# A change to a kernel

A Trainium2 kernel in raw Bass. Each change is traced through the code before it is run; then its result is given, and at the end why.

## The inputs

From the reference program:

~~~python
D_MODEL = 1024
BATCH = 1
SEQ = 512
DEPTH = 4
N_MIXERS = 3
N_MLA_LAYERS = (DEPTH + 2) // 3
N_SWA_LAYERS = (DEPTH + 1) // 3
N_FOX_LAYERS = DEPTH // 3
BLOCK = 128
NEG_INF = -1e30
RMS_EPS = 1e-6
LN_EPS = 1e-5
DEEPNORM_ALPHA = (2 * DEPTH) ** 0.25
DEEPNORM_BETA = (8 * DEPTH) ** -0.25
MLA_HEADS = 16
MLA_NOPE_DIM = 64
MLA_ROPE_DIM = 32
MLA_V_DIM = 64
MLA_Q_RANK = 384
MLA_KV_RANK = 256
ROPE_THETA = 10000.0
MLA_WIDTH = MLA_HEADS * MLA_V_DIM
MLA_IN = MLA_Q_RANK + MLA_KV_RANK + MLA_ROPE_DIM + MLA_WIDTH
SWA_Q_HEADS = 16
SWA_KV_HEADS = 4
SWA_GROUP = SWA_Q_HEADS // SWA_KV_HEADS
SWA_HEAD_DIM = 64
WINDOW = 128
SWA_WIDTH = SWA_Q_HEADS * SWA_HEAD_DIM
SWA_KV_WIDTH = SWA_KV_HEADS * SWA_HEAD_DIM
SWA_IN = 2 * SWA_WIDTH + 2 * SWA_KV_WIDTH
FOX_HEADS = 16
FOX_HEAD_DIM = 64
FOX_WIDTH = FOX_HEADS * FOX_HEAD_DIM
FOX_IN = 4 * FOX_WIDTH + FOX_HEADS
DEPTH_2 = 1
HEAD_DIM = 64
MIX_WIDTH = D_MODEL
GROUP_WIDTH = MIX_WIDTH // 4
CONV_WIDTH = 3
IDX_HEADS = 8
def setup_inputs(seed=0):
    out = dict(first_inputs(seed))
    for name, value in second_inputs(seed + 1).items():
        if name != "x":
            out[name + "_2"] = value
    return out
def setup_inputs(seed=0):
    import zlib
    import numpy as np
    out = dict(_drawn_inputs(seed))
    spreads = {}
    factors = {'mla_q_norm': 8.0, 'mla_kv_norm': 8.0, 'swa_sinks': 7.72, 'g_ple_2': 23.548}
    for name, (base, spread) in spreads.items():
        noise = np.random.default_rng([zlib.crc32(name.encode()), seed]).standard_normal(out[name].shape)
        drawn = base * np.exp(spread * noise) if base else spread * noise
        out[name] = jnp.asarray(drawn.astype(out[name].dtype))
    for name, factor in factors.items():
        out[name] = (out[name] * factor).astype(out[name].dtype)
    return out
~~~

## The kernel

This version passes the check below. Parts that the changes do not touch are left out, as marked.

~~~python
from contextlib import ExitStack
import numpy as np
import concourse.bass as bass
from concourse import mybir
F32 = mybir.dt.float32
F32R = mybir.dt.float32r
I32 = mybir.dt.int32
ALU = mybir.AluOpType
ACT = mybir.ActivationFunctionType
P = 128
S = 512
T = S // P
D = 1024
KD = D // P
# ... lines 15 to 28 left out
D_FF = 2816
KF = D_FF // P
KF_A = 16
# ... lines 32 to 37 left out
RING = 4
RAW = 3
LEAD = 3
UNIT = 1024
CAUSAL_KEYS = [128, 256, 384, 512]
WINDOW_KEYS = [128, 256, 256, 256]
VF_PARTS = [(0, 3), (3, 6), (6, 8)]
# ... lines 45 to 50 stand in the diff
def plan_units(w):
    units = []
    def tile(name, src, c0, n=P):
        units.append((name, KD, n, [(None, 0, n, reads(src, c0, c0 + n))], 0))
    def values(src, c0):
        for half in range(2):
            units.append(("v", KD // 2, 256, [(None, 0, 256, reads(src[half * 512:(half + 1) * 512, :], c0, c0 + 256))], 0))
    def rows(name, src, n, first=0):
        for k in range(first, first + n):
            units.append((name, 1, D, [(0, 0, D, src[k * P:(k + 1) * P, :])], 0))
    def mla(j):
# ... lines 62 to 99 left out
        rows("out", w["mla_w_out"][j], KD)
    mla(0)
# ... lines 102 to 110 stand in the diff
        tile("gate", swa, D + 512 + i * P)
    rows("out", w["swa_w_out"][0], KD)
    fox = w["fox_w_in"][0]
    for k0, k1 in VF_PARTS:
        units.append(("vf", k1 - k0, 256 + HEADS, [(None, 0, 256, reads(fox[k0 * P:k1 * P, :], 2 * D, 2 * D + 256)),
# ... lines 116 to 131 left out
    cq, iq, ik, iw, dq = 1024, 1792, 2304, 2368, 2376
# ... lines 133 to 136 left out
        tile("iq", w_in, iq + i * P)
    for c in range(2):
        for part in range(3):
# ... lines 140 to 155 left out
    for lo, hi in ((0, KF_A), (KF_A, KF)):
        for m in range(lo, hi):
            tile("ff_gate", w["w_gate_up_2"][0], m * P)
            tile("ff_up", w["w_gate_up_2"][0], D_FF + m * P)
# ... lines 160 to 163 left out
def build(nc, w, consts, out):
    units = plan_units(w)
    ctx = ExitStack()
    with ctx:
# ... lines 168 to 172 left out
        OTh, OTl = sb("OTh", [P, KD, S], F32R), sb("OTl", [P, KD, S], F32R)
        QKh, QKl = sb("QKh", [P, 8, S], F32R), sb("QKl", [P, 8, S], F32R)
        AB = sb("AB", [P, 8192])
        x_tok = AB[:, 0:T * D].rearrange("p (t n) -> p t n", t=T)
        V = sb("V", [P, T, 256])
        VV = [V, sb("V_odd", [P, T, 256])]
        G = sb("G", [P, 8, S])
        PB = AB[:, T * D:8192]
# ... lines 181 to 205 left out
        banks = ctx.enter_context(nc.psum_tensor("banks", [P, 8, S], F32))
        bank = [banks[:, i, :] for i in range(8)]
# ... lines 208 to 214 left out
        vec = [PB[:, 0:1024], PB[:, 1024:2048]]
        YT = PB[:, 2048:3072]
        HT = [YT, PB[:, 3072:4096]]
# ... lines 218 to 224 left out
        grp = sem("grp")
        bank_free = [sem("bank_free0"), sem("bank_free1")]
        g_hi = sem("g_hi")
# ... lines 228 to 235 left out
        y_done = sem("y_done")
        y_sum = sem("y_sum")
        y3 = sem("y3")
        x_new = sem("x_new")
        dev_done = sem("dev_done")
        src_done = sem("src_done")
        xt_done = sem("xt_done")
        xt_hi, xt_lo = sem("xt_hi"), sem("xt_lo")
# ... lines 244 to 247 left out
        win_in, tri_in, pool_in, p_in, rel_in, onehot_in, rel_dma = (
            sem(n) for n in ("win_in", "tri_in", "pool_in", "p_in", "rel_in", "onehot_in", "rel_dma"))
# ... lines 250 to 291 left out
        place = {}
        slot_at, raw_at, fix_at, n_fix = [0] * RAW, [], [], 0
        for u, unit in enumerate(units):
# ... lines 295 to 298 left out
        def view(t, u, ring):
            _, nk, ncol, _, _ = units[u]
# ... lines 301 to 385 left out
        def _(pe):
# ... lines 387 to 391 left out
            def unit(name):
                assert units[c.u][0] == name, (name, units[c.u][0])
                pe.wait_ge(lo_done, c.u + 1)
                h, l = view(w_hi, c.u, RING), view(w_lo, c.u, RING)
                c.u += 1
                return h, l
# ... lines 398 to 413 left out
            opened = []
            def columns(part, lo, hi, first, last):
                h, l, o, n0 = part
                nk, m = h.shape[1], h.shape[2]
                for k in range(nk):
                    mm = three(o[0:m, lo - n0:hi - n0], h[:, k, :], l[:, k, :], XTh[:, k, lo:hi], XTl[:, k, lo:hi],
                               first and k == 0, last and k == nk - 1)
                    if last and k < nk - 1:
                        weave()
                return mm
            def tile(name, n0=0):
                if opened:
                    part, done = opened.pop(0)
                    assert part[3] == n0
                    mm = columns(part, n0, done, False, True)
                else:
                    h, l = unit(name)
                    mm = columns((h, l, begin(), n0), n0, S, True, True)
# ... lines 432 to 455 stand in the diff
                tile(name)
                for h in heads:
                    ready[c.head + h] = c.g
            def pair_values(p):
                values()
                ready_pv[c.pair + p] = c.g
            def values(head=0):
                parts = [unit("v"), unit("v")]
                for half in range(2):
                    o = begin()
                    for t in (2 * half, 2 * half + 1):
                        ts = slice(t * P, (t + 1) * P)
                        for k in range(KD):
# ... lines 469 to 475 left out
            def attention(heads, between=None):
# ... lines 477 to 493 left out
                def turn(i):
                    hd, a = heads[i], a0 + i
                    pe.wait_ge(p_done, a + 1)
                    for j in (0, 1, 3, 2):
                        if j != 3 and a:
                            pe.wait_ge(t_free, 3 * (a - 1) + j + 1)
                        for t in hd.tiles(j):
                            col = hd.at[t] + j * P - ((t + 1) * P - hd.keys[t])
                            o = (hd.pn[1] if j == 3 else 0) + (t - j) * P
                            mm = nc.tensor.transpose(bank[PT_BANK[j]][:, o:o + P], SB[a % 2][:, col:col + P], ident[:, :])
                        if j != 1:
                            mm.then_inc(t_done, 1)
# ... lines 506 to 527 left out
            def pair_attention(pairs, fill, ahead):
                a0, n_pairs = c.pair, len(pairs)
                t_first = [c.tch + 2 * len(pairs[0].t_chunks) * i for i in range(n_pairs)]
                def scores(i, ch):
# ... lines 532 to 553 left out
                    for t in pr.s_chunks[ch]:
                        ts, ks, cols = at(t)
                        if pr.aug:
                            rows, r0, _ = pr.aug
# ... lines 558 to 569 left out
                def turn(i, x, ch):
                    if i < 0 or ch >= len(pairs[i].t_chunks):
                        return
                    pr, a = pairs[i], a0 + i
                    pe.wait_ge(pnorm, 2 * a + x + 1)
                    if c.tch >= 2:
                        pe.wait_ge(pt_free, c.tch - 1)
                    o = 0
                    for j in pr.t_chunks[ch]:
                        for t in pr.tiles(j):
                            col = pr.at[t] + j * P - ((t + 1) * P - pr.keys[t])
                            mm = nc.tensor.transpose(bank[4 + c.tch % 2][:, o:o + P], SBP[a % 2][x][:, col:col + P], ident[:, :])
                            o += P
                    mm.then_inc(pt_done, 1)
                    c.tch += 1
# ... lines 585 to 640 left out
            def row_step(k, t, src, part, first, last):
                for half in range(2):
                    ah, al = src(k, slice(t * P, (t + 1) * P))
                    hs = slice(half * S, (half + 1) * S)
                    mm = three(bank[2 * t + half][:, :], ah, al, part[0][:, 0, hs], part[1][:, 0, hs], first, last)
# ... lines 646 to 651 left out
            def out_ahead(name, src, k, chunk_at=None):
                pe.wait_ge(ps_free, c.sch)
                if chunk_at:
                    groups_stored(pe, chunk_at(k))
                else:
                    pe.wait_ge(po_lo, c.pair + k + 1)
                begun.append(unit(name))
# ... lines 659 to 665 stand in the diff
                held = RING if last else 0
                for k in range(n - held):
                    ahead = k < len(begun)
                    if chunk_at:
                        groups_stored(pe, chunk_at(k))
                    elif paired:
                        pe.wait_ge(po_lo, c.pair - KD + k + 1)
                    part = begun[k] if ahead else unit(name)
                    for t in range(T):
# ... lines 675 to 680 left out
                        mm = row_step(k, t, src, part, k == 0 and (first or t == T - 1), False)
                    gone.append(mid(mm))
                if not last:
                    return
                begun.clear()
                if chunk_at:
                    groups_stored(pe, chunk_at(n - 1))
                elif paired:
# ... lines 689 to 714 stand in the diff
                    pe.wait_ge(src_done, c.src + 1)
                    c.src += 1
                else:
                    pe.wait_ge(*ready)
                for half in range(2):
                    for i in range(4):
                        ch = 4 * half + i
                        mm = nc.tensor.transpose(bank[2 * t + half][:, i * P:(i + 1) * P],
                                                 src(t)[:, ch * P:(ch + 1) * P], ident[:, :])
                    mm.then_inc(xt_done, 1)
                    c.xt += 1
            def of(*tiles):
                return lambda k, ts: (tiles[0][:, k, ts], tiles[1][:, k, ts])
            def mla(j):
# ... lines 729 to 817 left out
                        query(i + 3)
# ... lines 819 to 833 stand in the diff
            pe.wait_ge(pool_cst, 2)
            for n in range(2):
# ... lines 836 to 847 stand in the diff
                elif pos == 2 and -1 <= i < 7:
                    tile("gate")
            pair_attention(swa_pairs(), fill, lambda k: out_ahead("out", of(OTh, OTl), k))
            vf = []
            def value_part(o, t, n):
                ts = slice(t * P, (t + 1) * P)
                k0, k1 = VF_PARTS[n]
                for k in range(k0, k1):
                    mm = three(o[:, 0:256 + HEADS], XTh[:, k, ts], XTl[:, k, ts], vf[n][0][:, k - k0, :], vf[n][1][:, k - k0, :],
                               k == 0, k == KD - 1)
                return mm
            def value_rows(t, at):
                place[c.g] = at
                o = begin()
# ... lines 862 to 871 stand in the diff
                    for x in range(2):
# ... lines 873 to 879 stand in the diff
            released()
            ready_pv[c.pair] = c.g
            def fill(i, pos):
# ... lines 883 to 902 left out
                    tile("gate")
# ... lines 904 to 923 stand in the diff
                keys = CAUSAL_KEYS[t]
# ... lines 925 to 929 left out
                for half in range(2):
                    for p, (qp, kp) in enumerate(((QKh, QKh), (QKh, QKl), (QKl, QKh))):
# ... lines 932 to 962 left out
            def src(k, ts):
                return OTh[:, OUT_ORDER[k], ts], OTl[:, OUT_ORDER[k], ts]
            def chunk_at(k):
# ... lines 966 to 989 stand in the diff
            for cc in range(2):
                place[c.g] = cc
                o = begin()
                pe.wait_ge(p_in, 16)
# ... lines 994 to 1001 stand in the diff
                gone.append(mid(row_step(k, ROWS[3], src, ple[k], k == 0, False)))
            for k in range(4, KD - 2):
                part = unit("ple_gate")
                for t in range(T):
                    mm = row_step(k, t, src, part, False, False)
                gone.append(mid(mm))
            parts = []
            def project(t):
                pe.wait_ge(ple_sg, t + 1)
                for i in range(2):
                    mm = row_step(i, t, of(QKh, QKl), parts[2 + i], i == 0, i == 1)
                mm.then_inc(y_done, 1)
                c.tile += 1
            for t in range(T):
# ... lines 1016 to 1021 left out
                mm.then_inc(y_done, 1)
# ... lines 1023 to 1029 left out
        def _(sp):
            sp.dma_start(ident[:, :], consts["ident"]).then_inc(ident_in, 16)
            for t in range(T):
                sp.dma_start(x_tok[:, t, :], w["x"][0, t * P:(t + 1) * P, :]).then_inc(x_in[t], 16)
# ... lines 1034 to 1038 left out
            for u in range(NU):
                if u >= RAW:
                    sp.wait_ge(lo_done, u - RAW + 1)
                if u == conv0:
                    sp.wait_ge(rel_dma, 16 * 8)
                    sp.wait_ge(xt_lo, mark["mixed"])
# ... lines 1045 to 1056 left out
            for t in range(T):
                sp.wait_ge(fin, t + 1)
                sp.dma_start(out[0, t * P:(t + 1) * P, :], x_tok[:, t, :]).then_inc(out_done, 16)
            sp.wait_ge(out_done, 16 * T)
        @block.scalar
        def _(act):
# ... lines 1063 to 1072 left out
            def early():
                split(c.u + LEAD)
                c.early = True
            def advance(n=1):
                for _ in range(n):
                    if not c.early:
                        split(c.u + LEAD)
                    c.early = False
                    c.u += 1
# ... lines 1082 to 1086 left out
            def group():
                act.wait_ge(grp, c.g + 1)
                c.g += 1
                return bank[place.get(c.g - 1, PROJ + (c.g - 1) % 2)]
            def stored(ins):
                ins.then_inc(bank_free[(c.g - 1) % 2], 1)
            def hi(dst, src, scale=1.0):
                nc.scalar.activation(dst, src, ACT.Copy, scale=scale).then_inc(g_hi, 1)
                c.hi += 1
            def pair(slot):
# ... lines 1097 to 1123 left out
            def attention(heads, between=None):
# ... lines 1125 to 1136 left out
                def turned(i):
# ... lines 1138 to 1166 left out
            def pair_attention(pairs, fill):
                a0, n_pairs = c.pair, len(pairs)
                def exps(i, x):
# ... lines 1170 to 1172 left out
                    b, n0 = a % 2, 4 * x
# ... lines 1174 to 1182 left out
                def norm(i, x):
                    if not 0 <= i < n_pairs or pairs[i].gate is not None:
                        return
                    pr, b = pairs[i], (a0 + i) % 2
                    c.inv += 1
                    act.wait_ge(pinv, c.inv)
                    for t in range(T):
                        sc = pr.score(b, x, t)
                        ins = nc.scalar.activation(sc, sc, ACT.Copy, scale=ri[:, b, 4 * x + t:4 * x + t + 1])
                    ins.then_inc(pnorm, 1)
                def turned(i):
# ... lines 1194 to 1241 left out
            def spill(t):
                act.dma_start(x_spill[t], x_tok[:, t, :]).then_inc(x_out, 16)
                c.spill += 1
            def reload(src):
                if c.spill:
                    act.wait_ge(x_out, 16 * c.spill)
                for t in ROWS:
                    act.dma_start(x_tok[:, t, :], src(t)).then_inc(x_back[t], 16)
            def turned_tile(t, save=False):
                ts = slice(t * P, (t + 1) * P)
                for half in range(2):
                    act.wait_ge(xt_done, c.xt + 1)
                    c.xt += 1
                    nc.scalar.activation(XTh[:, 4 * half:4 * half + 4, ts],
                                         bank[2 * t + half][:, :].rearrange("p (k n) -> p k n", k=4), ACT.Copy)\
                        .then_inc(xt_hi, 1)
                if save:
                    spill(t)
# ... lines 1260 to 1277 left out
            def rms(src):
# ... lines 1279 to 1283 left out
            def x_squares(t):
                act.wait_ge(x_new, c.sq + 1)
                c.sq += 1
                rms(x_tok[:, t, :])
            def y_squares(t, last_saved):
                if last_saved and t == T - 1:
                    act.wait_ge(y_sum, 1)
                else:
                    act.wait_ge(y_done, c.tile + 1)
                c.tile += 1
                rms(banks[:, 2 * t:2 * t + 2, :].rearrange("p a b -> p (a b)"))
# ... lines 1295 to 1322 stand in the diff
                    act.dma_start(COS[rows, :], consts["rope"][0:ROPE, :]).then_inc(rope_in[j], 16)
                    act.dma_start(SIN[rows, :], consts["rope"][ROPE:2 * ROPE, :]).then_inc(rope_in[j], 16)
            def mla(j):
                def latent(i):
                    advance()
# ... lines 1328 to 1342 left out
                for n in range(1, 4):
                    nc.scalar.activation(QKh[ROPE * n:ROPE * n + ROPE, 7, :], QKh[0:ROPE, 7, :].bitcast(F32), ACT.Copy).then_inc(kr_done, 1)
                for i in range(5):
                    act.wait_ge(c_tmp, 5 * j + i + 1)
                    nc.scalar.activation(OTh[:, i, :], G[:, 2 + i, :], ACT.Copy).then_inc(c_hi, 1)
# ... lines 1348 to 1365 left out
                def fill(i, pos):
# ... lines 1367 to 1373 left out
                    elif i % 2 and i < 5:
                        g = (i + 3) // 2
                        if pos == 1:
                            rope(g)
                            query(i + 3)
                            if i < 0:
                                advance()
# ... lines 1381 to 1385 left out
                    elif pos == 1 and i < 7:
                        advance()
# ... lines 1388 to 1391 left out
                groups_stored(act, c.g)
# ... lines 1393 to 1399 stand in the diff
                turned_tile(t)
            for u in range(LEAD):
# ... lines 1402 to 1404 left out
            mla(0)
# ... lines 1406 to 1414 stand in the diff
                nn = 512 if n == 0 else REL_L - 512
                stored(nc.scalar.activation(REL_V[:, n * 512:n * 512 + nn], o[0:8, 0:nn], ACT.Copy, scale=1.0 / SCALE))
# ... lines 1417 to 1428 stand in the diff
                elif pos == 2 and -1 <= i < 7:
                    advance()
# ... lines 1431 to 1437 left out
            layer_tail(save=True)
            act.wait_ge(rel_dma, 16 * 8)
            act.wait_ge(xt_lo, c.xt)
# ... lines 1441 to 1461 left out
            def pair_tile(slot):
                advance()
                hi(QKh[:, slot, :], group()[:, :])
# ... lines 1465 to 1498 left out
            layer_tail(save=True)
            mla(1)
            act.wait_ge(xt_lo, c.xt)
            advance()
            o = group()
            nc.scalar.activation(IW, o[HD:HD + IDX_HEADS, :], ACT.Copy)
            for x in range(2):
                hi(QKh[HD * x:HD * x + HD, 4, :], o[0:HD, :])
            def index_query(i):
                advance()
# ... lines 1509 to 1514 stand in the diff
            c.own += 1
            act.wait_ge(own, c.own)
# ... lines 1517 to 1523 stand in the diff
                for h in range(4):
# ... lines 1525 to 1530 left out
            def pair_tile(slot):
                advance()
                hi(QKh[:, slot, :], group()[:, :])
            def pool_tile(cc):
                advance()
# ... lines 1536 to 1555 left out
            from_tmp(OTh[:, 3, :])
# ... lines 1557 to 1565 left out
            reload(lambda t: x_spill[t])
# ... lines 1567 to 1573 stand in the diff
                    stored(nc.scalar.activation(SG[m % 2], group()[:, :], ACT.Silu))
                    advance()
# ... lines 1576 to 1578 left out
                if lo == 0:
                    advance(hi_m)
                    act.wait_ge(w_mid, mark["y3"])
# ... lines 1582 to 1588 stand in the diff
            for t in range(T):
                act.wait_ge(y_done, c.tile + max(1, 2 * t))
# ... lines 1591 to 1594 left out
        def _(dve):
# ... lines 1596 to 1600 left out
            def group():
                dve.wait_ge(grp, c.g + 1)
                c.g += 1
                return bank[place.get(c.g - 1, PROJ + (c.g - 1) % 2)]
            def stored(ins):
                ins.then_inc(bank_free[(c.g - 1) % 2], 1)
            def lo(dst, src, h):
# ... lines 1608 to 1610 left out
            def pair(slot):
# ... lines 1612 to 1645 left out
            def attention(heads, between=None):
# ... lines 1647 to 1675 left out
                def norm(i):
                    hd, a = heads[i], a0 + i
                    b = a % 2
                    dve.wait_ge(exp_done, a + 1)
                    if hd.sink is not None:
                        link(nc.vector.tensor_tensor(rs[:, b, 0:4], rs[:, b, 0:4], es[:, b, 0:4], ALU.add))
                    link(nc.vector.reciprocal(ri[:, b, 0:4], rs[:, b, 0:4]))
                    for t in range(T):
                        ins = nc.vector.tensor_scalar(hd.score(b, t), hd.score(b, t), ri[:, b, t:t + 1], None, ALU.mult)
                    ins.then_inc(p_done, 1)
# ... lines 1686 to 1695 left out
                def rest(i):
# ... lines 1697 to 1701 left out
                    lo(l[rows, ch, :], src, h[rows, ch, :]).then_inc(bank_free[(g - 1) % 2], 1)
# ... lines 1703 to 1718 left out
            def pair_attention(pairs, fill):
# ... lines 1720 to 1758 left out
                def norm(i, x):
                    if not 0 <= i < n_pairs:
                        return
                    pr, a = pairs[i], a0 + i
                    b, ns = a % 2, slice(4 * x, 4 * x + 4)
                    dve.wait_ge(pexp, 2 * a + x + 1)
                    if pr.sinks is not None:
                        link(nc.vector.tensor_tensor(rs[:, b, ns], rs[:, b, ns], es[:, b, ns], ALU.add))
                    if pr.gate is None:
                        nc.vector.reciprocal(ri[:, b, ns], rs[:, b, ns]).then_inc(pinv, 1)
                        return
                    link(nc.vector.reciprocal(ri[:, b, ns], rs[:, b, ns]))
                    for t in range(T):
                        ins = nc.vector.tensor_scalar(pr.score(b, x, t), pr.score(b, x, t), ri[:, b, 4 * x + t:4 * x + t + 1],
                                                      None, ALU.mult, ALU.add, accum_out=unused[:, t:t + 1])
                    ins.then_inc(pnorm, 1)
# ... lines 1775 to 1818 left out
                c.pair += n_pairs
            def low(t):
                ts = slice(t * P, (t + 1) * P)
                for half in range(2):
                    dve.wait_ge(xt_hi, c.xt + 1)
                    c.xt += 1
# ... lines 1825 to 1842 stand in the diff
            def h_norm(n, t, gain):
                r = inverse()
                if n > 1:
                    dve.wait_ge(xt_done, xt0[0] + 2 * (n - 1))
                nc.vector.scalar_tensor_tensor(HT[t % 2], x_tok[:, t, :], r, gain, ALU.mult, ALU.mult).then_inc(src_done, 1)
            def ln_tail(i):
                xt0[0] = c.xt
                def make(n, t):
# ... lines 1851 to 1853 left out
                    dve.wait_ge(y_done, c.tile + 1)
                    c.tile += 1
                    y = y_of(t)
                    link(nc.vector.scalar_tensor_tensor(y, x_tok[:, t, :], ALPHA, y, ALU.mult, ALU.add))
# ... lines 1858 to 1860 left out
                    c.ln += 1
                    dve.wait_ge(ln_var, c.ln)
# ... lines 1863 to 1873 stand in the diff
                    if i == 0:
                        dve.wait_ge(vec_in[n], 32)
                    if n == 4:
                        dve.wait_ge(x_back[t], 16 * 5)
                    y = y_of(t)
                    c.tile += 1
                    if last_saved and t == T - 1:
                        dve.wait_ge(y_done, c.tile)
                        nc.vector.tensor_tensor(y, y, Y3, ALU.add).then_inc(y_sum, 1)
# ... lines 1883 to 1889 stand in the diff
                    c.g += 1
                    stored(nc.vector.reciprocal(DV[n], DV[n]))
                    groups_stored(dve, c.g)
                    for i in range(lo, hi):
                        nc.vector.scalar_tensor_tensor(G[:, 2 + i, :], G[:, 2 + i, :], qg[:, j, i:i + 1], DV[n],
                                                       ALU.mult, ALU.mult).then_inc(c_tmp, 1)
                def low_latent(i):
                    dve.wait_ge(c_hi, 5 * j + i + 1)
                    nc.vector.tensor_tensor(OTl[:, i, :], G[:, 2 + i, :], OTh[:, i, :].bitcast(F32), ALU.subtract).then_inc(c_lo, 1)
# ... lines 1899 to 1904 left out
                lo(QKl[0:ROPE, 7, :], RA[0:ROPE, :], QKh[0:ROPE, 7, :]).then_inc(kr_done, 1)
# ... lines 1906 to 1968 left out
            for t in range(T):
                low(t)
            dve.wait_ge(cst, N_CST)
            dve.wait_ge(ident_in, 16)
            nc.vector.tensor_scalar(nsink[:, :], sink[:, :], -1.0, None, ALU.mult)
# ... lines 1974 to 1987 stand in the diff
                    query_pair(i + 3)
# ... lines 1989 to 1993 left out
            for rows in (QKh, QKl):
# ... lines 1995 to 2007 left out
            def pair_tile(slot):
                o = group()
                stored(lo(QKl[:, slot, :], o[:, :], QKh[:, slot, :]))
# ... lines 2011 to 2041 left out
            lo(QKl[0:HD, 4, :], o[0:HD, :], QKh[0:HD, 4, :])
            stored(lo(QKl[HD:P, 4, :], o[0:HD, :], QKh[HD:P, 4, :]))
            for i in range(4):
                o = group()
                stored(lo(QKl[:, i, 0:S - P], o[:, 0:S - P], QKh[:, i, 0:S - P]))
                if i == 1:
                    c.g += 1
            groups_stored(dve, c.g)
            def idx_block(n):
                t, h0 = 1 + n // 2, n % 2 * 4
                for h in range(4):
# ... lines 2053 to 2104 left out
            def pair_tile(slot):
                o = group()
                stored(lo(QKl[:, slot, :], o[:, :], QKh[:, slot, :]))
# ... lines 2108 to 2149 left out
            for t in range(T):
# ... lines 2151 to 2153 left out
                dve.wait_ge(y_done, c.tile + min(2 * t + 3, 2 * T))
# ... lines 2155 to 2158 left out
                nc.vector.tensor_tensor(x_tok[:, t, :], x_tok[:, t, :], YT, ALU.add).then_inc(fin, 1)
        @block.gpsimd
        def _(pool):
# ... lines 2162 to 2168 left out
            def fix(u):
                if u < NU and units[u][4]:
                    _, nk, ncol, _, _ = units[u]
# ... lines 2172 to 2254 left out
    for group, names in ((w, {n: inputs[n] for n in _INS}), (consts, tables())):
# ... lines 2256 to 2263 left out
~~~

## The check

Each version is built for the chip and then run in the instruction-level simulator with its race detector on. The run must end, and the outputs must be finite and agree with the reference within bounds. A version can fail by a data race, a semaphore race, a deadlock, NaN or inf, wrong values, a read of memory that it has not written, or a refusal by the build. The simulator fills memory that was never written with NaN and refuses most reads of bytes that still belong to an earlier tile.

## Change 1, to the kernel above

~~~diff
--- before.py
+++ after.py
@@ -45,6 +45,7 @@
 FOX_VALUES = {-1: 1, 2: 2, 5: 3}
 OUT_ORDER = (0, 1, 2, 3, 6, 7, 4, 5)
 ROWS = (3, 2, 1, 0)
+TURNS = {"ln": {(1, 3): 0, (2, 3): 1, (3, 3): 2}, "rms": {(2, 1): 0, (3, 1): 1}, "ln_rms": {(3, 1): 0, (3, 2): 1}}
 MLA_OUT = [5, 6, 7, 3, 4, 0, 1, 2]
 def reads(src, c0, c1):
     return src[:, c0:c1].rearrange("(k p) n -> p k n", p=P)
@@ -102,9 +103,9 @@
     swa = w["swa_w_in"][0]
     for i in range(2):
         tile("k", swa, D + i * P)
+    tile("q", swa, 0)
     values(swa, D + 256)
-    for i in range(2):
-        tile("q", swa, i * P)
+    tile("q", swa, P)
     for i in range(8):
         if i + 2 < 8:
             tile("q", swa, (i + 2) * P)
@@ -432,24 +433,33 @@
                 end(mm)
                 weave()
                 released()
-            def open_half(name, n0):
+            def open_half(name, n0=0):
                 n = len(opened)
-                if n == 2:
-                    place[c.g + n] = 4
+                if n >= 2:
+                    place[c.g + n] = 2 + n
                 h, l = unit(name)
                 part = (h, l, begin(n), n0)
                 columns(part, 256, S, True, False)
                 opened.append((part, 256))
-            def halves(*batches):
-                def early(n):
-                    if n < len(batches):
-                        for name, n0 in batches[n]:
-                            open_half(name, n0)
-                    elif opened[0][0][3] < P:
-                        part = opened[0][0]
-                        columns(part, P, 256, False, False)
-                        opened[0] = (part, P)
+            def early_ln(*names):
+                def early(turn):
+                    open_half(names[0])
+                    open_half(names[1])
+                    turn(3)
+                    open_half(names[2])
                 return early
+            def early_ff(turn):
+                open_half("ff_gate")
+                turn(2)
+                open_half("ff_up")
+                open_half("ff_gate")
+                turn(3)
+            def early_mixed(turn):
+                open_half("ik")
+                for _ in range(3):
+                    open_half("iq", P)
+                turn(2)
+                turn(3)
             ready, ready_v = {}, {}
             ready_q, ready_pv, ready_rope, mixed_at = {}, {}, {}, {}
             def head_tile(name, *heads):
@@ -659,7 +669,7 @@
                 for t in range(2):
                     row_step(k, t, src, begun[k], k == 0, False)
                     weave()
-            def out_rows(name, n, src, first=True, last=True, turned=None, lag=1, chunk_at=None, early=None):
+            def out_rows(name, n, src, first=True, last=True, turned=None, turn_at=None, chunk_at=None, early=None):
                 paired = bool(begun)
                 if not begun:
                     groups_stored(pe, c.g)
@@ -689,26 +699,23 @@
                     pe.wait_ge(po_lo, c.pair)
                 parts = []
                 at0 = c.xt
+                def turn(n_row):
+                    turn_tile(ROWS[n_row], turned)
                 for n_row, t in enumerate(ROWS):
                     for i in range(held):
                         if n_row == 0:
                             parts.append(unit(name))
-                        if lag == 2 and n_row >= 2 and i == held - 1:
-                            turn_tile(ROWS[n_row - 2], turned)
                         mm = row_step(n - held + i, t, src, parts[i], False, i == held - 1)
                         if n_row == T - 1 and i < held - 1:
                             gone.append(mid(mm))
-                    mm.then_inc(y_done, 1)
-                    c.tile += 1
-                    if lag == 1 and n_row:
-                        turn_tile(ROWS[n_row - 1], turned)
+                        if i == held - 1:
+                            mm.then_inc(y_done, 1)
+                            c.tile += 1
+                        if (n_row, i) in turn_at:
+                            turn(turn_at[n_row, i])
                 gone.append((y_done, c.tile))
                 pe.wait_ge(xt_lo, at0 + 4)
-                for n_row in range(T - lag, T):
-                    early(n_row - (T - lag))
-                    turn_tile(ROWS[n_row], turned)
-                pe.wait_ge(xt_lo, at0 + 6)
-                early(lag)
+                early(turn)
                 pe.wait_ge(xt_lo, c.xt)
             def turn_tile(t, src, ready=None):
                 if ready is None:
@@ -819,15 +826,20 @@
                 def src(k, ts):
                     return OTh[:, MLA_OUT[k], ts], OTl[:, MLA_OUT[k], ts]
                 pair_attention(mla_pairs(), fill, lambda k: out_ahead("out", src, k))
-                out_rows("out", KD, src, turned=(lambda t: HT[t % 2]) if j else (lambda t: x_tok[:, t, :]), lag=2 if j else 1,
-                         early=halves((("ik", 0), ("iq", P)), (("iq", P),)) if j else halves((("k", 0), ("k", 0))))
+                out_rows("out", KD, src, turned=(lambda t: HT[t % 2]) if j else (lambda t: x_tok[:, t, :]),
+                         turn_at=TURNS["ln_rms" if j else "ln"], early=early_mixed if j else early_ln("k", "k", "q"))
             pe.wait_ge(ident_in, 16)
             for t in range(T):
                 turn_tile(t, lambda t: x_tok[:, t, :], (x_in[t], 16))
             pe.wait_ge(xt_lo, c.xt)
             mla(0)
+            def pair_tile(name, p):
+                tile(name)
+                ready_q[c.pair + p] = c.g
             for i in range(2):
                 tile("k")
+            pair_tile("q", 0)
+            place[c.g] = 5
             values()
             pe.wait_ge(onehot_in, 16)
             pe.wait_ge(cst, N_CST)
@@ -836,12 +848,8 @@
                 o = begin()
                 nn = 512 if n == 0 else REL_L - 512
                 end(nc.tensor.matmul(o[0:8, 0:nn], rel_t[:, :], REL_1H[:, n * 512:n * 512 + nn], start=True, stop=True))
-            def pair_tile(name, p):
-                tile(name)
-                ready_q[c.pair + p] = c.g
             def fill(i, pos):
                 if pos == 0 and i == -2:
-                    pair_tile("q", 0)
                     pair_tile("q", 1)
                 elif pos == 1 and -1 <= i < 5:
                     pair_tile("q", i + 3)
@@ -862,10 +870,7 @@
                 for n in range(3):
                     mm = value_part(o, t, n)
                 end(mm)
-            def vf_early(n):
-                if n:
-                    value_rows(ROWS[2], 4)
-                    return
+            def vf_early(turn):
                 o = [begin(x) for x in range(2)]
                 for m in range(3):
                     vf.append(unit("vf"))
@@ -873,7 +878,10 @@
                         mm = value_part(o[x], ROWS[x], m)
                         if m == 2:
                             end(mm)
-            out_rows("out", KD, of(OTh, OTl), turned=lambda t: x_tok[:, t, :], early=vf_early)
+                turn(3)
+                pe.wait_ge(xt_lo, c.xt - 2)
+                value_rows(ROWS[2], 4)
+            out_rows("out", KD, of(OTh, OTl), turned=lambda t: x_tok[:, t, :], turn_at=TURNS["ln"], early=vf_early)
             value_rows(ROWS[3], 5)
             released()
             released()
@@ -904,20 +912,19 @@
                 elif pos == 3 and i in FOX_VALUES:
                     pair_values(2 * FOX_VALUES[i])
             pair_attention(fox_pairs(), fill, lambda k: out_ahead("out", of(OTh, OTl), k))
-            out_rows("out", KD, of(OTh, OTl), turned=lambda t: x_tok[:, t, :], early=halves((("c", 0), ("c", 0))))
+            out_rows("out", KD, of(OTh, OTl), turned=lambda t: x_tok[:, t, :], turn_at=TURNS["ln"], early=early_ln("c", "c", "c"))
             mla(1)
             mark["mixed"] = c.xt
             tile("ik")
             at_ik = c.g
-            tile("iq", n0=P)
-            tile("iq", n0=P)
+            for _ in range(3):
+                tile("iq", n0=P)
             o = begin()
             groups_stored(pe, at_ik)
             for t in range(1, T):
                 mm = nc.tensor.transpose(o[:, IDX_HEADS * (t - 1):IDX_HEADS * t], IW[:, t * P:(t + 1) * P],
                                          ident[HD:HD + IDX_HEADS, HD:HD + IDX_HEADS])
             end(mm)
-            tile("iq", n0=P)
             tile("iq", n0=P)
             def idx_block(n):
                 t, h0 = 1 + n // 2, n % 2 * 4
@@ -966,24 +973,26 @@
                 return at_mixed if k < 4 else mixed_at[c.pair - 8 + k]
             pe.wait_ge(idx_r, 24)
             pair_attention(rel_pairs(), fill, lambda k: out_ahead("out", src, k, chunk_at))
-            out_rows("out", KD, src, turned=lambda t: HT[t % 2], lag=2, chunk_at=chunk_at,
-                     early=halves((("ff_gate", 0), ("ff_up", 0)), (("ff_gate", 0),)))
+            out_rows("out", KD, src, turned=lambda t: HT[t % 2], turn_at=TURNS["rms"], chunk_at=chunk_at, early=early_ff)
             ple = []
             def ple_step(k, t):
                 row_step(k, t, of(XTh, XTl), ple[k], k == 0, False)
-            def ple_early(n):
-                for k in (2 * n, 2 * n + 1) if n < 2 else (0, 1):
-                    if n < 2:
-                        ple.append(unit("ple_gate"))
-                    for t in ROWS[0:2] if n < 2 else ROWS[2:3]:
+            def ple_early(turn):
+                for k in range(4):
+                    ple.append(unit("ple_gate"))
+                    for t in ROWS[0:2]:
                         ple_step(k, t)
+                    if k in (0, 2):
+                        turn(2 + k // 2)
+                pe.wait_ge(xt_lo, c.xt - 2)
+                ple_step(0, ROWS[2])
             for lo, hi in ((0, KF_A), (KF_A, KF)):
                 for m in range(lo, hi):
                     tile("ff_gate")
                     tile("ff_up")
                 out_rows("down", hi - lo, lambda k, ts: (ff_dst[lo + k][0][:, ff_dst[lo + k][2], ts],
                                                          ff_dst[lo + k][1][:, ff_dst[lo + k][2], ts]),
-                         first=lo == 0, last=lo > 0, turned=lambda t: HT[t % 2], lag=2, early=ple_early)
+                         first=lo == 0, last=lo > 0, turned=lambda t: HT[t % 2], turn_at=TURNS["rms"], early=ple_early)
                 if lo == 0:
                     mark["y3"] = c.sq
                     pe.wait_ge(y3, 2)
@@ -994,8 +1003,8 @@
                 for t in range(T):
                     mm = nc.tensor.transpose(o[:, t * P:(t + 1) * P], misc[:, 256 * t + cc * P:256 * t + (cc + 1) * P], ident[:, :])
                 end(mm)
-            ple_step(2, ROWS[2])
-            ple_step(3, ROWS[2])
+            for k in range(1, 4):
+                ple_step(k, ROWS[2])
             groups_stored(pe, c.g)
             src = of(XTh, XTl)
             for k in range(4):
@@ -1295,28 +1304,39 @@
             def ln_deviation():
                 c.ln += 1
                 deviation([(0, 1, mv[:, 1:2], 1.0, 1)], (ln_var, c.ln))
-            def normed_tail(n, y=True, last_saved=False, save=False):
+            def rms_tail(n, last_saved=False):
                 advance(n - LEAD)
-                for i in range(T + 2):
-                    if 2 <= i < T:
-                        turned_tile(ROWS[i - 2], save)
-                    if i < T:
-                        if y:
-                            y_squares(ROWS[i], last_saved)
-                        else:
-                            ln_deviation()
-                    if 0 < i <= T:
+                for i in range(T):
+                    if i == T - 1:
+                        advance(2)
+                    if i >= 2:
+                        turned_tile(ROWS[i - 2])
+                    if i:
                         x_squares(ROWS[i - 1])
-                    if i == 2:
-                        advance(2)
-                    elif i == 3:
-                        advance(LEAD - 2)
-                    elif i >= T:
-                        turned_tile(ROWS[i - 2], save)
-                        if i == T:
-                            early()
-                if not y:
-                    c.tile += T
+                    y_squares(ROWS[i], last_saved)
+                advance(LEAD - 2)
+                x_squares(ROWS[T - 1])
+                turned_tile(ROWS[2])
+                turned_tile(ROWS[3])
+                early()
+            def layer_tail_normed():
+                advance(KD - LEAD)
+                ln_deviation()
+                ln_deviation()
+                x_squares(ROWS[0])
+                x_squares(ROWS[1])
+                advance()
+                turned_tile(ROWS[0], True)
+                turned_tile(ROWS[1], True)
+                advance(LEAD - 1)
+                ln_deviation()
+                ln_deviation()
+                early()
+                x_squares(ROWS[2])
+                x_squares(ROWS[3])
+                turned_tile(ROWS[2], True)
+                turned_tile(ROWS[3], True)
+                c.tile += T
             def rope_tables(j):
                 for n in range(4):
                     rows = slice(ROPE * n, ROPE * n + ROPE)
@@ -1393,7 +1413,7 @@
                 reload((lambda t: x_spill[t]) if j else (lambda t: w["x"][0, t * P:(t + 1) * P, :]))
                 vectors(3 * j, w["ln_g"][3 * j], w["ln_b"][3 * j], *([w["g_mix_pre_2"][0]] if j else []))
                 if j:
-                    normed_tail(KD, y=False, save=True)
+                    layer_tail_normed()
                 else:
                     layer_tail(save=True)
             for t in range(T):
@@ -1406,9 +1426,13 @@
             act.wait_ge(xt_lo, c.xt)
             act.dma_start(misc[:, 0:256], consts["window"]).then_inc(win_in, 16)
             act.dma_start(REL_1H, consts["onehot"]).then_inc(onehot_in, 16)
+            def query_pair(p):
+                advance()
+                hi(QKh[:, 4 + p % 4, :], group()[:, :])
             for i in range(2):
                 advance()
                 doubled(2 * i)
+            query_pair(0)
             value_units()
             for n in range(2):
                 o = group()
@@ -1417,12 +1441,8 @@
             groups_stored(act, c.g)
             def rel_rows(h):
                 act.dma_start(scratch[h:h + 1, 0:32], REL_V[h:h + 1, None, 0:REL_L].to_broadcast([1, 32, REL_L])).then_inc(rel_dma, 16)
-            def query_pair(p):
-                advance()
-                hi(QKh[:, 4 + p % 4, :], group()[:, :])
             def fill(i, pos):
                 if pos == 0 and i == -2:
-                    query_pair(0)
                     query_pair(1)
                 elif pos == 1 and -1 <= i < 5:
                     query_pair(i + 3)
@@ -1509,6 +1529,7 @@
                 hi(QKh[:, i, 0:S - P], group()[:, 0:S - P])
             index_query(0)
             index_query(1)
+            index_query(2)
             stored(nc.scalar.activation(iw_t[:, :, :], group()[:, 0:3 * IDX_HEADS].rearrange("p (t h) -> p t h", t=3), ACT.Copy))
             act.dma_start(V2, consts["counts"]).then_inc(pool_in, 16)
             nc.scalar.activation(PB[:, 3840:4096], zmask[:, 0:256], ACT.Copy).then_inc(own, 1)
@@ -1517,7 +1538,6 @@
             for i in range(4):
                 r = HD * (i % 2)
                 act.dma_start(POOL_W[i // 2][r:r + HD, r:r + HD], w["pool_w_2"][0, i]).then_inc(pool_in, 16)
-            index_query(2)
             index_query(3)
             def idx_block(n):
                 keys = CAUSAL_KEYS[1 + n // 2]
@@ -1567,7 +1587,7 @@
             vectors(4, w["g_mix_post_2"][0], w["g_ffn_pre_2"][0])
             act.dma_start(misc[:, 0:D].rearrange("p (t n) -> p t n", t=T),
                           w["p_2"][0, 0].rearrange("(t p) n -> p t n", p=P)).then_inc(p_in, 16)
-            normed_tail(KD)
+            rms_tail(KD)
             for lo, hi_m in ((0, KF_A), (KF_A, KF)):
                 for m in range(lo, hi_m):
                     advance()
@@ -1582,7 +1602,7 @@
                     for half in range(2):
                         nc.scalar.activation(Y3[:, half * S:half * S + S], bank[6 + half][:, :], ACT.Copy).then_inc(y3, 1)
             vectors(5, w["g_ffn_post_2"][0], w["g_ple_2"][0])
-            normed_tail(KF - KF_A, last_saved=True)
+            rms_tail(KF - KF_A, last_saved=True)
             for cc in range(2):
                 hi(QKh[:, cc, :], group()[:, :])
             advance(KD + 2)
@@ -1825,18 +1845,6 @@
                     ks = slice(4 * half, 4 * half + 4)
                     nc.vector.tensor_tensor(XTl[:, ks, ts], bank[2 * t + half][:, :].rearrange("p (k n) -> p k n", k=4),
                                             XTh[:, ks, ts].bitcast(F32), ALU.subtract).then_inc(xt_lo, 1)
-            def tail(make, norm=None):
-                lag = 2 if norm else 1
-                for i in range(T + lag):
-                    if norm and 2 <= i < T:
-                        low(ROWS[i - 2])
-                    if i < T:
-                        make(i, ROWS[i])
-                        c.src += 1
-                    if norm and 0 < i <= T:
-                        norm(i - 1, ROWS[i - 1])
-                    if i >= (T if norm else 1):
-                        low(ROWS[i - lag])
             def y_of(t):
                 return banks[:, 2 * t:2 * t + 2, :].rearrange("p a b -> p (a b)")
             xt0 = [0]
@@ -1863,11 +1871,23 @@
                     link(nc.vector.scalar_tensor_tensor(y, y, mv[:, 0:1], vec[0], ALU.subtract, ALU.mult))
                     r = inverse()
                     ins = nc.vector.scalar_tensor_tensor(x_tok[:, t, :], y, r, vec[1], ALU.mult, ALU.add)
-                    if i == 3:
-                        ins.then_inc(x_new, 1)
-                    else:
-                        ins.then_inc(src_done, 1)
-                tail(make, (lambda n, t: h_norm(n, t, V[:, :, :].rearrange("p a b -> p (a b)"))) if i == 3 else None)
+                    ins.then_inc(x_new if i == 3 else src_done, 1)
+                def norm(n):
+                    h_norm(n, ROWS[n], V[:, :, :].rearrange("p a b -> p (a b)"))
+                if i == 3:
+                    for n in (0, 2):
+                        make(n, ROWS[n])
+                        make(n + 1, ROWS[n + 1])
+                        norm(n)
+                        norm(n + 1)
+                        low(ROWS[n])
+                        low(ROWS[n + 1])
+                    return
+                for n in range(T):
+                    make(n, ROWS[n])
+                    if n:
+                        low(ROWS[n - 1])
+                low(ROWS[T - 1])
             def rms_tail(n, last_saved=False):
                 xt0[0] = c.xt
                 def make(i, t):
@@ -1883,7 +1903,15 @@
                     r = inverse()
                     link(nc.vector.scalar_tensor_tensor(y, y, r, vec[0], ALU.mult, ALU.mult))
                     nc.vector.tensor_tensor(x_tok[:, t, :], x_tok[:, t, :], y, ALU.add).then_inc(x_new, 1)
-                tail(make, lambda i, t: h_norm(i, t, vec[1]))
+                for i in range(T):
+                    if i >= 2:
+                        low(ROWS[i - 2])
+                    if i:
+                        h_norm(i - 1, ROWS[i - 1], vec[1])
+                    make(i, ROWS[i])
+                h_norm(T - 1, ROWS[T - 1], vec[1])
+                low(ROWS[2])
+                low(ROWS[3])
             def mla(j):
                 def scaled(n, lo, hi):
                     dve.wait_ge(rms_dev, 2 * j + n + 1)
@@ -1974,14 +2002,14 @@
             mla(0)
             for i in range(2):
                 doubled(2 * i)
-            c.g += 4
-            dve.wait_ge(win_in, 16)
             def query_pair(p):
                 o = group()
                 stored(lo(QKl[:, 4 + p % 4, :], o[:, :], QKh[:, 4 + p % 4, :]))
+            query_pair(0)
+            c.g += 4
+            dve.wait_ge(win_in, 16)
             def fill(i, pos):
                 if pos == 0 and i == -2:
-                    query_pair(0)
                     query_pair(1)
                     dve.wait_ge(x_out, 16 * T)
                 elif pos == 1 and -1 <= i < 5:
~~~

### Trace

1. Hunks in order.
   - `TURNS`: new table keyed by (row, held index).
   - `plan_units` swa: `q` 0 moves ahead of the two `v` units.
   - PE `open_half`, `early_ln`, `early_ff`, `early_mixed`: up to four opened parts, `place[c.g + n] = 2 + n`, so banks 4 and 5.
   - PE `out_rows`: turns placed by `turn_at`; `xt_lo`, `y_done`, `gone`.
   - PE swa: q0 before `values()`, `place[c.g] = 5`. `vf_early`: turn(3), then a wait on xt_lo.
   - PE mixed: three `iq` tiles before the IW transposes, one after. `early_ff` and `ple_early` reordered; `ple_step` 1 to 3 for `ROWS[2]`.
   - ACT: `rms_tail`, `layer_tail_normed`, swa `query_pair(0)` moved, `index_query(2)` moved ahead of the `iw_t` copy.
   - DVE: `tail` removed, `ln_tail` and `rms_tail` unrolled, swa `query_pair(0)` before `c.g += 4`.

2. Unit order, swa. Plan: k, k, q0, v, v, q1, then (q2, gate0), (q3, gate1) and so on. PE: `early_ln("k","k","q")` takes k, k, q; `values()` takes v, v; fill at (-2, 0) takes q1; i = -1 takes q2 then gate. i = 4 takes q7, and i = 5, 6 take gates only, as the plan's guard `i + 2 < 8` gives. The orders agree.

3. Group order, swa, with G the first k: k G, k G+1, q0 G+2 (bank 4), values G+3 (bank 5) and G+4, rel G+5 and G+6. ACT: two `doubled`, `query_pair(0)`, values, rel. DVE: two `doubled`, `query_pair(0)`, `c.g += 4`. All three engines end at G+7. Banks 4 and 5 belong to t = 2, `ROWS[1]`, whose reads end at `pe.wait_ge(xt_lo, at0 + 4)`. Closed.

4. `rms_tail`. ACT sequence: y0, x0, y1, turned0, x1, y2, advance(2), turned1, x2, y3, advance(1), x3, turned2, turned3, early. DVE inverses: make0, norm0, make1, norm1, make2, norm2, make3, norm3. The deviation orders agree. Could ACT's advance(2) block a turn? It splits new units N0 and N1, whose slots are freed by row 3 at i = 0 and i = 1. Those matmuls precede `turn(1)` at (3, 1), and that turn needs norm1, fed by x1, which ACT issued before advance(2). No cycle. N2 follows y3, waits for row 3 at i = 2, and is ready for the third `open_half`.

5. `HT` reuse. `h_norm` for n = 2 waits `xt_done` at xt0 + 2, the end of turn(0); n = 3 waits xt0 + 4. Turn order is unchanged, so both buffers are free when rewritten.

6. `layer_tail_normed`. ACT: dev0, dev1, x0, x1, N0, turned0, turned1, N1, N2, dev2, dev3, N3, x2, x3, turned2, turned3. DVE: make0, make1, norm0, norm1, low0, low1, then the same for rows 2 and 3. Inverses agree. At most two deviations are outstanding (x0 may be issued before make1 has read dev1; x1 waits `x_new` 2, after that read), as the old order also allowed.
   Does the fourth opened unit hang PE? N3 needs `gone` of the last `out` unit, `(y_done, c.tile)`, already reached. `early()` issues it after dev3, which needs only make2 and make3. PE reaches turn(2) after opening N3. No cycle.

7. Mixed layer, PE. With G now the group of `ik`:
   - `tile("ik")`: G.
   - `for _ in range(3): tile("iq", n0=P)`: G+1, G+2 (bank 4), G+3 (bank 5).
   - `o = begin()` with the IW transposes: G+4.
   - the last `tile("iq", n0=P)`: G+5.
   The old order was ik G, iq G+1, iq G+2, IW G+3, iq G+4, iq G+5.

8. Mixed layer, ACT. `ik` G, then `index_query(0)`, `(1)`, `(2)` take G+1, G+2, G+3. `stored(nc.scalar.activation(iw_t ... group()[:, 0:3 * IDX_HEADS] ...))` takes G+4 and `index_query(3)` takes G+5. This matches PE.

9. Mixed layer, DVE. No hunk touches it. After the two `ik` stores (G), the loop is `for i in range(4): o = group()`, a `stored(lo(...))`, then `if i == 1: c.g += 1`.
   - i = 0: G+1. i = 1: G+2, then c.g skips G+3.
   - i = 2: `group()` waits for grp at G+5 and returns the bank of G+4, the IW transposes.
   - i = 3: G+5.
   The skip passes over iq2 instead of the IW group. The old order put IW at G+3, where this skip was right. Does any hunk shift DVE's c.g beforehand to repair it? The last DVE hunk is the swa one, and step 3 shows it balances. The mismatch stands.

10. Consequence for values. `lo(QKl[:, 2, ...], o, QKh[:, 2, ...])` subtracts iq2's high part from the IW bank, so the low part is garbage. Whether that reaches an output depends on the semaphores.

11. Consequence for semaphores. `stored` does `then_inc(bank_free[(c.g - 1) % 2], 1)`. Take G even.
   - Odd semaphore: G+1 from DVE; G+3 from nobody, because ACT's `index_query` uses only `hi`, which increments g_hi; G+5 from DVE.
   - Even semaphore: G, G+2, then G+4 from ACT's `iw_t` copy and again from DVE's i = 2.
   Odd is one short for ever, even one over.

12. Who waits on the odd count? PE's `begin()` for G+5 reuses the PROJ bank of that parity; its lines are left out. If it counts through G+3, PE stops there, and DVE's i = 3, waiting for grp at G+6, stops with it. If it waits only for G+1, PE goes on, and DVE reaches `groups_stored(dve, c.g)` with c.g = G+6. The printed uses of `groups_stored` ask for every group before c.g, and the odd semaphore cannot reach that count, since DVE itself would have to give later increments. Either way engines wait for ever. For G odd the parities swap, with the same result.

13. Could a race come first? DVE's i = 2 read and ACT's `iw_t` read touch the same bank with no order between them, since `lo` waits only for an earlier `hi`. The Trainium skill (PSUM) says ScalarE and VectorE reads of one bank and quadrant may collide. That depends on timing and on whether the detector counts reads against reads. The doubled even increment is another possible report, but its later waits lie behind the stall.

14. Remaining places. `ple_early` covers k = 0 to 3 for `ROWS[0:2]` and k = 0 for `ROWS[2]`; the following loop adds k = 1 to 3. Complete. `vf_early` waits `c.xt - 2` after turn(3), which is row 2's low part, as `value_rows(ROWS[2], 4)` needs.

15. Weighing. The stale `if i == 1: c.g += 1` is certain on every schedule: one store of iq2 is never signalled, and PE or DVE waits for it without end. A bank conflict between ACT and DVE is possible just before; wrong values would need the run to finish. The forecast is a hang in the second `mla` layer's following index section.

Verdict before the run: it deadlocks (chance of passing: 3 in 100).

### Result

The version failed with a data race.

~~~text
PsumBankConflict: PSUM bank conflict (core 0): DVE READ(banks) and the earlier Activation READ(banks) both use PSUM bank 7, partitions 0-31, and nothing orders them: the earlier instruction is Activation instruction #980 and engine DVE is only synchronized with Activation instructions through #979.
Prior Instruction I-12820 : ACT Activation wait:S[grp]>=190 out=[dt.float32@iw_t_set:[[24, 128], [1, 24]]] in=[dt.float32@banks_set+3584:[[4096, 128], [1, 24]], 0, 1, 0] func=ActivationFunctionType.Copy  update:S[bank_free1]++1
Current Instruction I-15662 : DVE TensorTensor wait:S[g_hi]>=121 out=[dt.float32r@QKl_set+1024:[[4096, 128], [1, 384]]] in=[dt.float32@banks_set+3584:[[4096, 128], [1, 384]], dt.float32@QKh_set+1024:[[4096, 128], [1, 384]]] op=AluOpType.subtract  update:S[bank_free1]++1
~~~

## Trying a fix

Step 9 found it. The ACT read #980 (waits grp 190, adds to bank_free1) is the `iw_t` copy from bank 7; the DVE subtract into `QKl_set+1024`, slot 2, is i = 2, sent to that bank by `if i == 1: c.g += 1`. The skip must follow i = 2.

~~~diff
--- before.py
+++ after.py
@@ -2073,5 +2073,5 @@
                 o = group()
                 stored(lo(QKl[:, i, 0:S - P], o[:, 0:S - P], QKh[:, i, 0:S - P]))
-                if i == 1:
+                if i == 2:
                     c.g += 1
             groups_stored(dve, c.g)
~~~

With G the group of `ik`, DVE now takes G+1, G+2 and G+3, skips G+4, which ACT alone stores, and takes G+5. Each group has one store and the final count is unchanged. The third `iq` is read from bank 5, and lines between that read and the bank's next use are left out. The later `rms_tail`, `early_ff` and `ple_early` lay behind the stop and may still hide a fault, though their printed orders agree. Chance of passing: 84 in 100.

The patched version passed the check.

The run confirms that the moved skip removes the reported conflict and that the printed orders after it hold in the simulator; the patched version was not run on a chip. The patch cures the fault and gives up nothing of the change: the third `iq` stays ahead of the IW transposes. The lines that next use bank 5 cannot all be read here, so that bank 5 is free for them rests on the run alone. No other skip needs mending in the printed lines.

## Why change 1 failed

The rule is in the message and in the Trainium skill on PSUM: two engines on one bank and quadrant must be ordered, reads against reads included.

Before the change, IW came after two `iq` groups, so the skip at i = 1 passed over it and kept DVE off the bank that ACT copied from.

A chip is exposed too: the skill measured errors and wrong read data when such reads overlap, and even without overlap DVE subtracts from the wrong bank. Not run on a chip.

The trace in hindsight. Steps 7 to 10 found the cause; the ranking in steps 13 and 15 went wrong. Step 13 says "That depends on timing and on whether the detector counts reads against reads". The check names a race detector, and the missing order was already established in that step. The PSUM page it cites includes reads against reads outright. An unordered pair is reportable on that ground, whatever the overlap.

The order of meeting was also printed: DVE makes the bad read at i = 2, while the stall of step 12 needs a later `begin()`, the i = 3 trip or `groups_stored(dve, c.g)`. The conflict therefore had to be ranked ahead of the hang. The hang itself was never reached by a run. Step 12 also says too much of the printed uses of `groups_stored`: `groups_stored(pe, at_ik)` passes an earlier count than c.g, and the lines of the helper are left out.

Step 11 worked with G even; the message makes G 185, so `bank_free1` gets the extra increment and `bank_free0` is one short. Step 13's second suspicion, the doubled increment, is gone in the patched version: DVE's third `iq` store there belongs to group 188 and increments `bank_free0`.

To carry over. When groups are reordered on the producing engine, recount every consumer's hard-coded skip, unchanged loops included. If a skip then puts two engines on one PSUM bank and quadrant with no order between them, rank that conflict, reads included, before any hang that lies later in the same engine's program.
